# A change to a kernel

A Trainium2 kernel in raw Bass. Each change is traced through the code before it is run; then its result is given, and at the end why.

## The inputs

From the reference program:

~~~python
D_MODEL = 1024
BATCH = 1
SEQ = 1024
DEPTH = 2
PLE_DIM = 256
MIX_WIDTH = D_MODEL
N_EVEN = (DEPTH + 1) // 2
N_ODD = DEPTH // 2
DEEPNORM_ALPHA = (2.0 * DEPTH) ** 0.25
DEEPNORM_BETA = (8.0 * DEPTH) ** -0.25
LN_EPS = 1e-5
RMS_EPS = 1e-6
DN_HEADS = 4
DN_DK = 128
DN_DV = 128
DN_WIDTH = DN_HEADS * DN_DV
DN_QKV = 2 * DN_HEADS * DN_DK + DN_WIDTH
DN_AB = 4 * DN_HEADS
DN_CONV = 5
DN_CHUNK = 64
RK_HEADS = 8
RK_HEAD = 64
RK_WIDTH = RK_HEADS * RK_HEAD
RK_DECAY_LORA = 64
RK_ICLR_LORA = 64
RK_SHIFT = 3 * RK_WIDTH + 2 * RK_DECAY_LORA + RK_ICLR_LORA
RK_GN_EPS = 64e-5
EVEN_SPLITS = [DN_QKV, DN_QKV + DN_AB, DN_QKV + DN_AB + DN_WIDTH, DN_QKV + DN_AB + DN_WIDTH + RK_SHIFT]
EVEN_IN = DN_QKV + DN_AB + DN_WIDTH + RK_SHIFT + RK_WIDTH
RK_SPLITS = [RK_WIDTH, 2 * RK_WIDTH, 3 * RK_WIDTH, 3 * RK_WIDTH + RK_DECAY_LORA, 3 * RK_WIDTH + 2 * RK_DECAY_LORA]
HY_WIDTH = MIX_WIDTH
HY_ORDER = 2
HY_SHORT = 3
HY_EMB = 33
HY_FILTER_WIDTH = 64
HY_TARGET = 1e-2
def setup_inputs(seed=0):
    out = dict(first_inputs(seed))
    for name, value in second_inputs(seed + 1).items():
        if name != "x":
            out[name + "_2"] = value
    return out
def setup_inputs(seed=0):
    import zlib
    import numpy as np
    out = dict(_drawn_inputs(seed))
    spreads = {}
    factors = {'dn_norm': 8.0,
     'rk_w2': 8.0,
     'rk_a0': 8.0,
     'rk_a2': 2.967,
     'rk_k_k': 8.0,
     'rk_k_a': 8.0,
     'rk_r_k': 4.063,
     'rk_ln_w': 8.0,
     'rk_ln_b': 8.0,
     'hy_conv_b': 8.0,
     'hy_ffn_w1': 5.451,
     'hy_ffn_b1': 8.0,
     'hy_ffn_w2': 5.875,
     'hy_ffn_b2': 8.0,
     'hy_ffn_w3': 5.767,
     'hy_ffn_b3': 8.0,
     'hy_ffn_freq': 8.0,
     'hy_ffn_out': 5.511,
     'hy_deltas': 8.0,
     'ple_norm': 4.399,
     'ada_b_2': 3.422,
     'norm1_gain_2': 8.0,
     'mla_q_a_gain_2': 8.0,
     'mla_w_q_b_2': 3.943,
     'mla_kv_a_gain_2': 8.0,
     'mla_q_gain_2': 8.0,
     'mla_k_gain_2': 8.0,
     'nsa_q_gain_2': 8.0,
     'nsa_kc_gain_2': 8.0,
     'nsa_ks_gain_2': 8.0,
     'nsa_kw_gain_2': 8.0,
     'cmp_pos_k_2': 8.0,
     'cmp_w1_k_2': 5.369,
     'cmp_w2_k_2': 5.106,
     'cmp_pos_v_2': 8.0,
     'norm2_gain_2': 8.0}
    for name, (base, spread) in spreads.items():
        noise = np.random.default_rng([zlib.crc32(name.encode()), seed]).standard_normal(out[name].shape)
        drawn = base * np.exp(spread * noise) if base else spread * noise
        out[name] = jnp.asarray(drawn.astype(out[name].dtype))
    for name, factor in factors.items():
        out[name] = (out[name] * factor).astype(out[name].dtype)
    return out
~~~

## The kernel

This version passes the check below. Parts that the changes do not touch are left out, as marked.

~~~python
from contextlib import ExitStack
import numpy as np
import concourse.bass as bass
from concourse import mybir
F32 = mybir.dt.float32
I32 = mybir.dt.int32
F32R = mybir.dt.float32r
BF16 = mybir.dt.bfloat16
ALU = mybir.AluOpType
ACT = mybir.ActivationFunctionType
AX = mybir.AxisListType
ds = bass.ds
T = 1024
D = 1024
P = 128
H2 = 512
LN_EPS = 1e-5
RMS_EPS = 1e-6
# ... lines 19 to 30 left out
    def sb(self, name, shape, dt=F32):
        return self.ctx.enter_context(self.nc.sbuf_tensor(f"{self.tag}_{name}", shape, dt))
    def sb2(self, name, shape):
        with self.nc.sbuf_tensor(f"{self.tag}_{name}_plain", shape, F32) as plain:
            pass
        return plain, self.sb(name, shape)
    def ps(self, name, shape, dt=F32):
        return self.ctx.enter_context(self.nc.psum_tensor(f"{self.tag}_{name}", shape, dt))
    def sem(self, name):
        self.sems.append(self.nc.alloc_semaphore(name=f"{self.tag}_{name}"))
        return self.sems[-1]
    def sem2(self, name):
        return [self.sem(f"{name}{u}") for u in range(2)]
# ... lines 44 to 51 left out
    def __init__(self, nc, name, tiles, split=False):
# ... lines 53 to 63 left out
    def free(self):
        self.ctx.close()
class Chain:
    def __init__(self, eng, sem, base=0):
        self.eng, self.sem, self.base, self.n = eng, sem, base, 0
    def __call__(self, ins):
        ins.then_inc(self.sem, 1)
        self.n += 1
        self.eng.wait_ge(self.sem, self.base + self.n)
def carry(eng, sem):
    eng.sem_inc(sem, 1)
def upper(dve, hi, x):
    return dve.tensor_copy(hi.bitcast(F32R), x)
def lower(dve, lo, x, hi):
    return dve.tensor_tensor(lo.bitcast(F32R), x, hi, ALU.subtract)
def parts(w, x):
    r = lambda t: t.bitcast(F32R)
    return [(r(w[a]), r(x[b])) for a, b in ((0, 0), (0, 1), (1, 0))]
class Weights:
    def __init__(self, st, kt, wt, split):
        self.kt, self.wt, self.split = kt, wt, split
        self.raw = st.sb("w", [P, 2, kt, P])
        if split:
            self.hi, self.lo = st.sb("w_hi", [P, 2, kt, P]), st.sb("w_lo", [P, 2, kt, P])
            self.upper_done, self.lower_done = st.sem2("w_upper"), st.sem2("w_lower")
        self.w_in = st.sem2("w_in")
    def load(self, sp, i, u, prod, per):
        if self.split:
            sp.wait_ge(self.lower_done[u], i)
        else:
            sp.wait_ge(prod[u], per * i)
        sp.dma_start(self.raw[:, u, :, :], self.wt(2 * i + u)).then_inc(self.w_in[u], 16)
    def divide(self, dve, i, u, prod, per):
        dve.wait_ge(self.w_in[u], 16 * i + 16)
        dve.wait_ge(prod[u], per * i)
        raw, hi, lo = (t[:, u, :, :].rearrange("p k m -> p (k m)") for t in (self.raw, self.hi, self.lo))
        upper(dve, hi, raw).then_inc(self.upper_done[u], 1)
        dve.wait_ge(self.upper_done[u], i + 1)
        lower(dve, lo, raw, hi).then_inc(self.lower_done[u], 1)
# ... lines 103 to 111 left out
def rows(ap, r, n=P):
    return ap[ds(r, n), :]
# ... lines 114 to 131 left out
        self.a, self.dst, self.lo, self.count = a, dst, lo, hi - lo
        self.part = 0 if lo == 0 else 1
        self.c, self.silu_c, self.b, self.g, self.one = (st.sb("mod_" + n, [P, m]) for n, m in (
            ("c", 8), ("silu", 8), ("bias", 48), ("gains", 16), ("one", 1)))
        self.w = st.sb("mod_w", [P, self.NB, 8, P])
        self.acc = st.sb("mod_acc", [P, hi - lo, P])
        self.mod = st.sb("mod", [P, 64])
        self.ps = st.ps("mod_ps", [P, H2])
        self.const_in, self.one_set, self.silu_done, self.w_in, self.added, self.prod, self.vec, self.stored = (
            st.sem("mod_" + n) for n in ("const_in", "one_set", "silu_done", "w_in", "added", "prod", "vec", "stored"))
# ... lines 142 to 152 left out
        for lo, n in ((self.lo, self.count), (48 + 8 * self.part, 8)):
# ... lines 154 to 167 left out
        ch = Chain(dve, self.added, self.KT * i)
# ... lines 169 to 183 left out
        ch = Chain(dve, self.vec)
# ... lines 185 to 193 left out
        self.a, self.consts, self.dst = a, c, dst
        self.pi = st.sb("rope_int", [P, T], I32)
        self.pf, self.n, self.z = (st.sb("rope_" + x, [P, T]) for x in ("pos", "n", "z"))
        self.cols = st.sb("rope_cols", [P, 4, 3])
        self.const_in, self.vec, self.done, self.stored, self.float_pos = (
            st.sem("rope_" + x) for x in ("const_in", "vec", "done", "stored", "float_pos"))
# ... lines 200 to 210 left out
        ch = Chain(dve, self.vec, 9 * i)
        col = lambda j: self.cols[:, ds(i, 1), j:j + 1].rearrange("p a b -> p (a b)")
# ... lines 213 to 218 left out
        for part in (PI_1, PI_2, PI_3):
# ... lines 220 to 265 left out
def linear(nc, tag, srcs, kt, wt, nt, dst, kind="copy", side=(), side_row=(0, 0), col=None, width=T,
           alpha=1.0, beside=None, split=True, unroll=False):
# ... lines 268 to 278 left out
            his, los = ([st.sb(f"{part}{n}", [P, kt, width]) for n in range(len(srcs))] for part in ("x_hi", "x_lo"))
# ... lines 280 to 290 left out
        scale = st.sb("scale", [P, nt]) if col is not None else None
        ps = st.ps("ps", [P, 2, halves, H2])
        src_in, col_in = [st.sem(f"src_in{k}") for k in range(0 if kept_in else kt)], st.sem("col_in")
        side_in, prod, func, mid_done, out_ready, stored = (
            st.sem2(n) for n in ("side_in", "prod", "func", "mid_done", "out_ready", "stored"))
# ... lines 296 to 309 left out
        with nc.Block(no_gpsimd_drain=True) as block:
# ... lines 311 to 414 left out
                def _(pool):
                    each(pool, nt // 2, lambda i: extra.gpsimd_turn(pool, i))
# ... lines 417 to 448 left out
def norm(nc, tag, src, kt, dst, scale, bias, eps, average, centre=False, gains=None):
# ... lines 450 to 456 left out
        rinv = st.sb("rinv", [P, T])
        avg = st.sb("avg", [P, P])
# ... lines 459 to 462 left out
        pm = st.ps("mean", [P, 2, H2])
        pv = st.ps("var", [P, 2, H2])
        const_in, mean_done, centred, squared, sq_used, root, inv, scaled = (
            st.sem(n) for n in ("const_in", "mean_done", "centred", "squared", "sq_used", "root", "inv", "scaled"))
        x_in = [st.sem(f"x_in{k}") for k in range(0 if kept_in else kt)]
        out_ready, stored, upper_done, lower_done = (
            st.sem(n) for n in ("out_ready", "stored", "upper_done", "lower_done"))
        consts = 1 + (len(gains) if gains is not None else 0)
        flat = lambda t: t[:, :, :].rearrange("p h t -> p (h t)")
        with nc.Block(no_gpsimd_drain=True) as block:
# ... lines 473 to 541 left out
def linear_conv(nc, tag, x, wt, nt, taps, w, dst, bias=False, silu=False, l2=None, shift=False,
                beside=None, fill=None):
    pad = taps // 2
    cols = taps + (1 if bias else 0)
# ... lines 546 to 549 left out
            raw = st.sb("raw", [P, 8, T])
# ... lines 551 to 554 left out
        wc = st.sb("taps", [P, nt, cols])
# ... lines 556 to 559 left out
            ps = st.ps("ps", [P, 2, 2, H2])
        pp = st.ps("product", [P, 2, 2, H2])
        const_in, edges, mid_w = (st.sem(n) for n in ("const_in", "edges", "mid_w"))
        prod, pre_in, tap, silu_done, squared, summed, plus_eps, root, inv, out_ready, stored = (
            st.sem2(n) for n in ("prod", "pre_in", "tap", "silu_done", "squared", "summed", "plus_eps", "root",
                                 "inv", "out_ready", "stored"))
# ... lines 566 to 568 left out
        flat = lambda t: t.rearrange("p h t -> p (h t)")
# ... lines 570 to 578 left out
        with nc.Block(no_gpsimd_drain=True) as block:
# ... lines 580 to 716 left out
            def _(pool):
                with pool.Fori(0, turns) as i:
                    extra.gpsimd_turn(pool, i)
                    for u in range(2):
                        pool.wait_ge(ready[u], per * i + per)
                        pool.dma_start(rows(dst, (2 * i + u) * P), last[:, u, :]).then_inc(stored[u], 16)
                for u in range(2):
                    pool.wait_ge(stored[u], 16 * turns)
# ... lines 725 to 728 left out
def delta_net(nc, tag, qkv, ab, a_log, dt_bias, consts, dst):
# ... lines 730 to 732 left out
    NH = 4
# ... lines 734 to 742 left out
        first = [st.ps(f"first{d}", [P, NH, P]) for d in range(2)]
        second = [st.ps(f"second{d}", [P, NH, P]) for d in range(2)]
        const_in, gate, gate_act, gate_t, zeroed = (
            st.sem(n) for n in ("const_in", "gate", "gate_act", "gate_t", "zeroed"))
# ... lines 747 to 755 left out
        at, x, xt, ys = ([st.sb(f"{n}{d}", [P, NH, RH]) for d in range(2)] for n in ("at", "x", "xt", "ys"))
# ... lines 757 to 760 left out
        block = lambda e: slice(RH * e, RH * e + RH)
# ... lines 762 to 770 left out
        with nc.Block(no_gpsimd_drain=True) as block_:
# ... lines 772 to 1266 left out
RH = 64
RPAIRS = 4
RCH = T // RH
def front(nc, tag, x, fill, wt, a, c, qkv, s_rk, gates, decayed, shared, last_decay):
    C = float(np.exp(-0.5))
    HT = H2
    NB, HB = T // P, HT // P
# ... lines 1274 to 1279 left out
    kind = [k for k, _ in order]
    source = [{"q": 0, "v": 8, "s": 12, "g": 26}[k] + i for k, i in order]
    at = {t: n for n, t in enumerate(order)}
# ... lines 1283 to 1295 left out
    with Stage(nc, tag) as st:
        raw_w, w_hi, w_lo = (st.sb(n, [P, 2, 8, P]) for n in ("w", "w_hi", "w_lo"))
        raw = st.sb("raw", [P, 8, T])
# ... lines 1299 to 1304 left out
        cw = st.sb("cols", [P, RPAIRS, 5])
# ... lines 1306 to 1315 left out
        pp = st.ps("product", [P, 2, 2, H2])
        spread, unit_spread_ps, unit, sums = (st.ps("spread", [P, HB, P]), st.ps("unit_spread", [P, HB, P]), st.ps("unit", [P, HB, P]),
                                              st.ps("sums", [P, H2]))
        w_in = st.sem2("w_in")
        x_in = [st.sem(f"x_in{k}") for k in range(8)]
        taps_in, const_in, fixed, edges, mid_w, w_upper, w_lower, upper_x, lower_x, prod, taken, tap = (
            st.sem(n) for n in ("taps_in", "const_in", "fixed", "edges", "mid_w", "w_upper", "w_lower", "upper_x", "lower_x",
                                "prod", "taken", "tap"))
        silu_done, squared, l2_summed, l2_root, l2_inv, l2_spread, l2_out = (
            st.sem(n) for n in ("silu_done", "squared", "l2_summed", "l2_root", "l2_inv", "l2_spread", "l2_out"))
# ... lines 1326 to 1334 left out
        HC = HT // RH
# ... lines 1336 to 1345 left out
                def load(n):
                    if n >= 2:
                        sp.wait_ge(w_lower, n - 1)
                    sp.dma_start(raw_w[:, n % 2, :, :], wt(source[n])).then_inc(w_in[n % 2], 16)
# ... lines 1350 to 1596 left out
                def divide(n):
                    u = n % 2
                    whole = lambda t: t[:, u, :, :].rearrange("p k m -> p (k m)")
                    dve.wait_ge(w_in[u], 16 * (n // 2) + 16)
                    dve.wait_ge(prod, max(n - 1, 0))
                    upper(dve, whole(w_hi), whole(raw_w)).then_inc(w_upper, 1)
                    dve.wait_ge(w_upper, n + 1)
                    lower(dve, whole(w_lo), whole(raw_w), whole(w_hi)).then_inc(w_lower, 1)
# ... lines 1605 to 1731 left out
def rwkv(nc, tag, decayed, shared, last_decay, consts, early, yk, early_in, prefetch):
# ... lines 1733 to 1735 left out
    GT = GROUP * RH
# ... lines 1737 to 1773 left out
                def load(q):
                    for d in range(2):
                        if q >= 2:
                            sp.wait_ge(per[d]["y_out"], GROUP * (q - 1))
                        at = GT * (q if d == 0 else RCH // GROUP - 1 - q)
                        split = lambda x: x.rearrange("n (k p) t -> p (n k) t", p=P)[:, :, at:at + GT]
                        to = given[d][q % 2].rearrange("p n k t -> p (n k) t")
                        sp.dma_start(to[:, 0:24, :], split(decayed[d])).then_inc(per[d][f"in{q % 2}"], 16)
                        sp.dma_start(to[:, 24:28, :], split(shared[2:3])).then_inc(per[d][f"in{q % 2}"], 16)
# ... lines 1783 to 1791 left out
            def _(pool):
                pool.wait_ge(const_in, 64)
                for i in range(RCH):
                    for d in range(2):
                        pool.wait_ge(per[d]["aa_ready"], i + 1)
                        pool.wait_ge(per[d]["y_done"], i * LV)
                        pool.tensor_tensor(off[d][:, 1:, :, :],
                                           turns[d][i % 2]["aa"][:, first, :].unsqueeze(1).to_broadcast([P, LV - 1, RPAIRS, RH]),
                                           masks[:, d, 1:, :].unsqueeze(2).to_broadcast([P, LV - 1, RPAIRS, RH]),
                                           ALU.mult).then_inc(per[d]["off_rest"], 1)
# ... lines 1802 to 2001 left out
def mixer_outputs(nc, tag, mix, early, yk, early_in, early_count, gates, shared, c, dn_cols, rk_cols):
    order = ("d0", "d1", "r0", "d2", "r1", "d3", "r2", "r3")
    NT, NB = len(order), T // P
# ... lines 2005 to 2223 left out
def hyena_project(nc, tag, x, fill, wt, w, dst, a, c, pm, inv_norm):
    NT, TAPS, HW = 24, 3, 64
# ... lines 2226 to 2285 left out
                def load(n):
                    if n >= 2:
                        pool.wait_ge(w_lower[n % 2], n // 2)
                    pool.dma_start(raw_w[:, n % 2, :, :], wt(n)).then_inc(w_in[n % 2], 16)
# ... lines 2290 to 2397 left out
                def divide(n):
                    u = n % 2
                    whole = lambda t: t[:, u, :, :].rearrange("p k m -> p (k m)")
                    dve.wait_ge(w_in[u], 16 * (n // 2) + 16)
                    dve.wait_ge(prod, max(n - 1, 0))
                    upper(dve, whole(w_hi), whole(raw_w)).then_inc(w_upper[u], 1)
                    dve.wait_ge(w_upper[u], n // 2 + 1)
                    lower(dve, whole(w_lo), whole(raw_w), whole(w_hi)).then_inc(w_lower[u], 1)
# ... lines 2406 to 2496 left out
            def _(dve):
                with dve.Fori(0, 4) as i:
                    for u in range(2):
                        dve.wait_ge(turned[u], i + 1)
                        dve.wait_ge(stored[u], 16 * i)
                        dve.tensor_copy(o[:, u, :, :], ps[:, u, :, :]).then_inc(copied[u], 1)
            @block.scalar
            def _(act):
                with act.Fori(0, 4) as i:
                    for u in range(2):
                        act.wait_ge(copied[u], i + 1)
                        act.dma_start(dst.rearrange("(j p) c -> p j c", p=P)[:, :, ds((2 * i + u) * P, P)],
                                      o[:, u, :, :]).then_inc(stored[u], 16)
                for u in range(2):
                    act.wait_ge(stored[u], 64)
# ... lines 2512 to 2819 left out
SCALE_M, SCALE_N = 96 ** -0.5, 64 ** -0.5
# ... lines 2821 to 2844 left out
def projections(nc, tag, hn, a, c, mod, rope, outs):
# ... lines 2846 to 2866 left out
    MB, MOD_LO, MOD_N = 2, 16, 32
# ... lines 2868 to 2911 left out
                def load(s):
                    n, (kind, i) = turn_of[s], SLOTS[s]
                    sp.wait_ge(lower_done, n)
                    src = a["w_q_b"][i] if kind == "qb" else a["w_in2"][W_TILE[kind][i]]
                    sp.dma_start(raw[:, 0:depth(s), :], src).then_inc(w_in, 16)
# ... lines 2917 to 3310 left out
def compress(nc, tag, k_src, v_src, a, c, table, kc_dst, vc_dst):
    N2 = 2 * NCMP
    with Stage(nc, tag) as st:
# ... lines 3314 to 3325 left out
        const_in, kv_in, h_mm, pos_out, silu_done, k_mm, vec, sq_done, summed, rooted, turned, v_mm, v_out, stored = (
# ... lines 3327 to 3376 left out
            def _(act):
                for n in range(4):
                    act.wait_ge(pos_out, n + 1)
                    act.activation(hid[:, n, :], ph[:, n, 0:N2], ACT.Silu, bias=pc[:, n:n + 1]).then_inc(silu_done, 1)
                act.wait_ge(vec, 1)
                act.activation(sq[:, :], kc[:, :], ACT.Square).then_inc(sq_done, 1)
                act.wait_ge(vec, 2)
                act.activation(r[:, :], r[:, :], ACT.Sqrt).then_inc(rooted, 1)
# ... lines 3385 to 3439 left out
            def _(pool):
                with pool.Fori(0, QB) as i:
                    pool.wait_ge(p_c, i + 1)
                    pool.dma_start(pct_dst[:, ds(i, 1)].rearrange("g a n m -> n (g a) m"),
                                   pt[:, :, :].rearrange("n (g h) t -> n g (h t)", g=2)).then_inc(stored, 16)
                    carry(pool, sp_carried)
                    pool.wait_ge(vec, NV * (i + 1))
                    pool.dma_start(sel_dst[:, :, ds(i, 1), :].rearrange("g p a n -> p (g a) n"), sel[:, :, :]).then_inc(stored, 16)
                pool.wait_ge(stored, 32 * QB)
# ... lines 3449 to 3472 left out
            def _(act):
                with act.Fori(0, QB) as n:
                    act.wait_ge(vec, NV * n + 3)
                    act.activation(e[:, :, :], s[:, :, :], ACT.Exp, scale=SCALE_N).then_inc(expd, 1)
                    act.wait_ge(sum_t, n + 1)
                    act.activation(st_[:, :, :], pst[:, 0:2, :], ACT.Copy).then_inc(sum_c, 1)
                    act.wait_ge(p_t, n + 1)
                    act.wait_ge(stored, 32 * n)
                    act.activation(pt[:, :, :], ppt[:, :, :], ACT.Copy).then_inc(p_c, 1)
# ... lines 3482 to 3515 left out
def attention(nc, tag, loops, turns, scale, bufs, loads, dst, build=None, consts=()):
# ... lines 3517 to 3536 left out
    half = len(heads) // 2
# ... lines 3538 to 3651 left out
def nsa_attention(nc, tag, qn, ksw, vs, vw, sel, pct, vc, gates, c, dst):
# ... lines 3653 to 3655 left out
    NS = len(flat)
# ... lines 3657 to 3677 left out
    with Stage(nc, tag) as st:
# ... lines 3679 to 3700 left out
        st_done, expd, pv_done, inv, gated, sel_read, win_read, summed, f_turned, f_copied, stored = (st.sem(n) for n in (
# ... lines 3702 to 3705 left out
        with nc.Block(no_gpsimd_drain=True) as block:
# ... lines 3707 to 3719 left out
            def _(sp):
                heads = qn.rearrange("(h d) t -> d h t", d=64)
                for g in range(2):
                    for h in range(2):
                        cols = slice(h * H2, h * H2 + H2)
                        for lo in (0, 64):
                            sp.dma_start(q[g][lo:lo + 64, :, cols], heads[:, 4 * g:4 * g + 4, cols]).then_inc(qk_in[g][h], 16)
                            for x in range(2):
                                src = ksw[x * P + 64 * g:x * P + 64 * g + 64, cols]
                                sp.dma_start(k[g][x][lo:lo + 64, cols], src).then_inc(qk_in[g][h], 16)
                for g in range(2):
                    for h in range(2):
                        cols = slice(h * H2, h * H2 + H2)
                        sp.wait_ge(f_copied, QB * g + 4 * h + 4)
                        out = dst[g * 256:g * 256 + 256].rearrange("(p c) t -> c p t", c=P)[:, :, cols]
                        sp.dma_start(out, ob[g][:, :, cols]).then_inc(stored, 16)
                sp.wait_ge(stored, 64)
            @block.tensor
            def _(pe):
# ... lines 3739 to 3803 left out
                def turn_back(u):
# ... lines 3805 to 3807 left out
                    pe.wait_ge(summed, u + 1)
                    for p in range(2):
                        cols = slice(p * P, p * P + P)
# ... lines 3811 to 3838 left out
            def _(dve):
# ... lines 3840 to 3855 left out
                def row_maxima(u, chunks):
# ... lines 3857 to 3859 left out
                    part = lambda n: y[:, :, 16 + n:20 + n:3].rearrange("p r k -> p k r")
# ... lines 3861 to 3868 left out
                    dve.tensor_scalar(part(0), mx[:, :, :], -1.0, None, ALU.mult).then_inc(m_hi, 1)
                    dve.wait_ge(m_hi, u + 1)
                    dve.scalar_tensor_tensor(rest[:, :, :], mx[:, :, :], -1.0, part(0), ALU.mult, ALU.subtract).then_inc(m_rest, 1)
                    dve.wait_ge(m_rest, u + 1)
                    dve.tensor_copy(part(1), rest[:, :, :]).then_inc(m_mid, 1)
                    dve.wait_ge(m_mid, u + 1)
                    dve.tensor_tensor(part(2), rest[:, :, :], part(1), ALU.subtract).then_inc(m_ready, 1)
                def normalise(u, x, s):
# ... lines 3877 to 3880 left out
                    dve.reciprocal(rs[:, x, :].unsqueeze(2), sums(x)[:, :, 64:65]).then_inc(inv, 1)
                    dve.wait_ge(inv, n + 1)
                    dve.tensor_tensor(rs[:, x, :].unsqueeze(2), rs[:, x, :].unsqueeze(2), gate, ALU.mult).then_inc(gated, 1)
                    dve.wait_ge(gated, n + 1)
# ... lines 3885 to 3888 left out
                    else:
# ... lines 3890 to 3892 left out
                        dve.tensor_tensor(comb[:, u % 2, :, :], comb[:, u % 2, :, :], wpart[:, :, :],
                                          ALU.add).then_inc(summed, 1)
# ... lines 3895 to 3900 left out
                dve.tensor_copy(maskt[:, :, :, :], masks[:, 2:4, :].unsqueeze(2).to_broadcast([P, 2, 4, P])).then_inc(made, 1)
# ... lines 3902 to 3919 left out
            def _(act):
                def copy_maxima(u):
# ... lines 3922 to 3924 left out
                    act.activation(mt[:, u % 2, :], ps[0:32, 0, :], ACT.Copy).then_inc(m_copied, 1)
                def copy_back(u):
                    g, b, _, _, _ = units[u]
                    act.wait_ge(f_turned, u + 1)
                    act.activation(ob[g][:, :, b * P:(b + 1) * P], ps[:, 0, 0:2 * P].rearrange("p (h t) -> p h t", t=P),
                                   ACT.Copy).then_inc(f_copied, 1)
                copy_maxima(0)
                for s in range(NS + 2):
                    if s < NS:
# ... lines 3934 to 3936 left out
                        act.activation(pt[:, s % 3, 0:len(step), :], pst[:, 2 * (s % 2):2 * (s % 2) + len(step), :], ACT.Exp,
                                       scale=SCALE_N).then_inc(expd, 1)
                        if last and u + 1 < NU:
                            copy_maxima(u + 1)
                    for u in range(NU):
                        if last_step[u] + 2 == s or (s == NS + 1 and last_step[u] + 2 > s):
                            copy_back(u)
def mla_attention(nc, tag, qm, km, vm, c, dst):
    HL = 4
    with Stage(nc, tag) as st:
        q, k = st.sb("q", [96, HL, T]), st.sb("k", [96, HL, T])
        v = st.sb("v", [P, QB, 64 * HL])
        causal = st.sb("causal", [P, T])
        def loads(i):
            heads = lambda x: x.rearrange("(h d) t -> d h t", d=P)[0:96, ds(i * HL, HL), :]
            return [(q[:, :, :], heads(qm)), (k[:, :, :], heads(km)),
                    (v[:, :, :], vm.rearrange("(b p) c -> p b c", p=P)[:, :, ds(i * 64 * HL, 64 * HL)])]
        turns = []
        for h in range(HL):
            for b in range(QB):
                piece = (k[:, h, 0:(b + 1) * P], causal[:, (QB - 1 - b) * P:], (lambda j, h=h: v[:, j, 64 * h:64 * h + 64]),
                         None, (b + 1) * P)
# ... lines 3959 to 3964 stand in the diff
    col = np.zeros((P, 4, 3), f)
    col[:, 0:2, 0] = np.tile(inv(32), 8)[:, None]
    for h in range(2):
        col[64 * h:64 * h + 16, 2:4, 0] = np.tile(inv(16), 2)[:, None]
    row = np.arange(P)
    col[:, 1, 0] *= np.where(row % 32 < 16, -1, 1)
    col[:, 3, 0] *= np.where(row % 16 < 8, -1, 1)
    col[:, 0::2, 1], col[:, 0::2, 2] = 0.25, 0.25 * TWO_PI
    def turned(rows_, starts, half):
        m = np.zeros((rows_, rows_), f)
        for s in starts:
            for j in range(half):
                m[s + half + j, s + j] = 1.0
                m[s + j, s + half + j] = 1.0
# ... lines 3979 to 4005 left out
def attention_layout(a):
    g = lambda n: np.asarray(a[n + "_2"])[0]
    cols = lambda v: np.asarray(v).reshape(-1, P).T
# ... lines 4009 to 4013 left out
    parts = np.split(w, np.cumsum([768, 256, 32, 512, 128, 128, 128, 128, 128, 128, 24, 1024]), axis=1)
# ... lines 4015 to 4036 left out
    o["w_down"] = wt(g("ffn_w_down"))
    return o
def second_block(nc, a, c, dram, h, mod, rope, out):
    w = lambda name: (lambda n: a[name][ds(n, 1)].rearrange("a p k m -> (a p) k m"))
    hn = Kept(nc, "hn", 8, split=True)
    norm(nc, "n1", h, 8, hn, None, None, RMS_EPS, c["avg1024"], gains=(mod[:, 48:56], mod[:, 0:8]))
    kv_raw, merge, vm = dram("kv_raw", 256, T), dram("merge", 2 * D, T), dram("vm", T, 512)
    qm, km, qn, ksw = dram("qm", D, T), dram("km", D, T), dram("qn", 512, T), dram("ksw", 256, T)
    vs, vw, gates = dram("vs", T, P), dram("vw", T, P), dram("gates", T, 24)
    projections(nc, "win", hn, a, c, mod, rope, {"kc": kv_raw[0:P], "vc": kv_raw[P:2 * P], "merge": merge, "vm": vm, "qm": qm,
                                                 "km": km, "qn": qn, "ksw": ksw, "vs": vs, "vw": vw, "gates": gates})
    hn.free()
    kc, vc = dram("kc", 64, 2 * NCMP), dram("vc", NCMP, 2, 64)
    compress(nc, "cmp", kv_raw[0:P], kv_raw[P:2 * P], a, c, rope[2:4], kc, vc)
    pct, sel = dram("pct", 2, QB, NCMP, 4 * P), dram("sel", 2, P, QB, 16)
    nsa_select(nc, "sel", qn, kc, gates, c, pct, sel)
# ... lines 4053 to 4072 stand in the diff
    for l in range(7):
        same = (i >> (l + 1)) == (j >> (l + 1))
        m[0, l] = same & ((i >> l) & 1 == 1) & ((j >> l) & 1 == 0)
        m[1, l] = same & ((i >> l) & 1 == 0) & ((j >> l) & 1 == 1)
    return m
def constants():
    f = np.float32
    j, i = np.meshgrid(np.arange(P), np.arange(P), indexing="ij")
    c = {"ident": np.eye(P, dtype=f), "avg1024": np.full((P, P), 1 / 1024, f), "avg128": np.full((P, P), 1 / 128, f),
         "ones128": np.ones((P, P), f)}
# ... lines 4083 to 4098 left out
def first_layout(a):
    cols = lambda v: np.asarray(v).reshape(-1, P).T
# ... lines 4101 to 4112 left out
    dn = g("dn_norm").reshape(P, 1, 1)
# ... lines 4114 to 4140 left out
def build(nc, a, out):
    c = {k[2:]: v for k, v in a.items() if k.startswith("c_")}
    def dram(name, *shape):
        return nc.dram_tensor(f"s_{name}", shape, F32, kind="Internal").ap()
    mod, rope = dram("mod", P, 64), dram("rope", 4, P, T)
    h = first_block(nc, a, c, dram, mod, rope)
    second_block(nc, a, c, dram, h, mod, rope, out)
def first_block(nc, a, c, dram, mod, rope):
# ... lines 4149 to 4151 left out
    with nc.sbuf_tensor("last_decay", [P, 2, RPAIRS, RCH], F32) as last_decay:
# ... lines 4153 to 4168 left out
def block_end(nc, a, c, dram, n, x, mix, held=None):
    KT = 8
    wt = lambda name, m: a[f"{name}{n}"][ds(m, 1)].rearrange("a p k m -> (a p) k m")
    h = dram(f"h{n}", D, T)
    with Stage(nc, f"be{n}") as st:
        avg, ident = st.sb("avg", [P, P]), st.sb("ident", [P, P])
        ln_g, ln_b, ple_g = (st.sb(m, [P, KT]) for m in ("ln_g", "ln_b", "ple_g"))
        hi, lo = (mix.hi, mix.lo) if held else (st.sb(m, [P, KT, T]) for m in ("hi", "lo"))
        if held:
            res, e, side, sq = (held.t[:, lo_:lo_ + n_, :] for lo_, n_ in ((0, KT), (KT, KT), (2 * KT, 2), (2 * KT + 2, 2)))
            acc = held.tile_at(2 * KT + 4)
        else:
            res, e = (st.sb(m, [P, KT, T]) for m in ("res", "e"))
            side, sq, acc = st.sb("side", [P, 2, T]), st.sb("sq", [P, 2, T]), st.sb("acc", [P, T])
        X0 = 0 if held else KT
        w, w_hi, w_lo = (st.sb(m, [P, 2, KT, P]) for m in ("w", "w_hi", "w_lo"))
        p_hi, p_lo = (st.sb(m, [P, 2, T]) for m in ("p_hi", "p_lo"))
        small = st.sb("small", [P, 32])
        ps, pm = st.ps("ps", [P, 2, 2, H2]), st.ps("pm", [P, 2, H2])
# ... lines 4188 to 4190 left out
        w_in, side_in, stored = (st.sem2(m) for m in ("w_in", "side_in", "stored"))
# ... lines 4192 to 4201 left out
        with nc.Block(no_gpsimd_drain=True) as block:
            @block.sync
            def _(sp):
                def load(g):
                    if g >= 2:
                        sp.wait_ge(w_lower, g - 1)
                    name = ("w_out", "ple_w", "ple_gate")[g // 8]
                    sp.dma_start(w[:, g % 2, 0:depth(g), :], wt(name, g % 8)).then_inc(w_in[g % 2], 16)
                def load_side(m):
                    if m >= 2:
                        sp.wait_ge(wo_out, m - 1)
                    sp.dma_start(side[:, m % 2, :], rows(x, m * P)).then_inc(side_in[m % 2], 16)
# ... lines 4214 to 4217 left out
                sp.dma_start(avg[:, :], c["avg1024"]).then_inc(avg_in, 16)
# ... lines 4219 to 4225 left out
                for m in range(8):
                    sp.wait_ge(h_ready, m + 1)
                    sp.dma_start(rows(h, m * P), side[:, m % 2, :]).then_inc(stored[m % 2], 16)
# ... lines 4229 to 4233 left out
            def _(pe):
                def product(g, after=None):
# ... lines 4236 to 4239 left out
                    elif 10 <= g < 18:
                        pe.wait_ge(e_out, g - 9)
                        pe.wait_ge(squared, g - 9 if g < 12 else g - 1)
# ... lines 4243 to 4246 left out
                    for k in range(depth(g)):
# ... lines 4248 to 4252 left out
                        for half in range(2):
                            part = slice(half * H2, (half + 1) * H2)
# ... lines 4255 to 4261 left out
                def add_squares(q, out, first, last):
                    pe.wait_ge(squared, q + 1)
# ... lines 4264 to 4276 left out
                pe.wait_ge(summed, 7)
# ... lines 4278 to 4344 left out
            def _(dve):
                def divide(g):
                    u = g % 2
                    dve.wait_ge(w_in[u], 16 * (g // 2) + 16)
                    if g >= 2:
                        dve.wait_ge(prod, g - 1)
                    raw, top, low = (t[:, u, 0:depth(g), :].rearrange("p k m -> p (k m)") for t in (w, w_hi, w_lo))
                    upper(dve, top, raw).then_inc(w_upper, 1)
                    dve.wait_ge(w_upper, g + 1)
                    lower(dve, low, raw, top).then_inc(w_lower, 1)
# ... lines 4355 to 4423 left out
~~~

## The check

Each version is built for the chip and then run in the instruction-level simulator with its race detector on. The run must end, and the outputs must be finite and agree with the reference within bounds. A version can fail by a data race, a semaphore race, a deadlock, NaN or inf, wrong values, a read of memory that it has not written, or a refusal by the build. The simulator fills memory that was never written with NaN and refuses most reads of bytes that still belong to an earlier tile.

## Change 1, to the kernel above

~~~diff
--- before.py
+++ after.py
@@ -3959,6 +3959,296 @@
                 turns.append((q[:, h, b * P:(b + 1) * P], [piece], None, h if b == QB - 1 else None, b))
         attention(nc, tag, 8 // HL, turns, SCALE_M, {"stage": st, "ident": c["ident"]}, loads, dst,
                   consts=[(causal[:, :], c["causal"])])
+def closing(nc, tag, o_mla, o_nsa, merge, h, x2, low, out, a, c, mod):
+    SLOTS = [("mg", n) for n in range(16)] + [("wo", n) for n in range(8)]
+    for part in range(2):
+        SLOTS += [("gu", 22 * part + n) for n in range(22)] + [("dn", 8 * part + n) for n in range(8)]
+    NS = len(SLOTS)
+    at = {x: s for s, x in enumerate(SLOTS)}
+    deep = lambda s: {"mg": 4, "wo": 8, "gu": 8, "dn": 11}[SLOTS[s][0]]
+    gus = lambda s: sum(kind == "gu" for kind, _ in SLOTS[0:s])
+    G_WO, G_SH, G_DN, G_N2 = 0, 8, 16, 24
+    with Stage(nc, tag) as st:
+        raw = st.sb("w", [P, 16, P])
+        w_hi, w_lo = st.sb("w_hi", [P, 2, 11, P]), st.sb("w_lo", [P, 2, 11, P])
+        x_hi, x_lo = st.sb("x_hi", [P, 8, T]), st.sb("x_lo", [P, 8, T])
+        (o_raw, f_hi), f_lo = st.sb2("f_hi", [P, 11, T]), st.sb("f_lo", [P, 11, T])
+        side, ya, yb = (st.sb(n, [P, 2, T]) for n in ("side", "ya", "yb"))
+        cols = st.sb("cols", [P, 32])
+        avg, one, bias = st.sb("avg", [P, P]), st.sb("one", [P, 1]), st.sb("bias", [P, 2])
+        rinv = side[:, 1, :]
+        taps = ya[:, 1, :].rearrange("p (k m) -> p k m", k=8)
+        pp = st.ps("product", [P, 2, 2, H2])
+        pm, pbias = st.ps("mean", [P, 2, H2]), st.ps("bias_ps", [P, H2])
+        flat = lambda t: t.rearrange("p h t -> p (h t)")
+        product = lambda s: flat(pp[:, s % 2, :, :])
+        const_in, one_set, upper_done, lower_done, prod, evac = (
+            st.sem(n) for n in ("const_in", "one_set", "upper_done", "lower_done", "prod", "evac"))
+        w_in, side_in, dn_side_in = st.sem2("w_in"), st.sem2("side_in"), st.sem("dn_side_in")
+        o_in = [st.sem(f"o_in{n}") for n in range(8)]
+        o_hi_done, o_lo_done, sig_done, gated, mg_sum, f_hi_done, f_lo_done = (
+            st.sem(n) for n in ("o_hi_done", "o_lo_done", "sig_done", "gated", "mg_sum", "f_hi_done", "f_lo_done"))
+        x2_made, x_hi_done, x_lo_done, squared, summed, root, inv = (
+            st.sem(n) for n in ("x2_made", "x_hi_done", "x_lo_done", "squared", "summed", "root", "inv"))
+        x2_stored, dn_stored = st.sem2("x2_stored"), st.sem2("dn_stored")
+        tapped, tap_sum, tap_done, bias_mm, bias_in, scaled, up_scaled, silu_done, ff_made, dn_made = (
+            st.sem(n) for n in ("tapped", "tap_sum", "tap_done", "bias_mm", "bias_in", "scaled", "up_scaled", "silu_done", "ff_made", "dn_made"))
+        raw_of = lambda s: raw[:, 0:11, :] if deep(s) == 11 else raw[:, 8 * (s % 2):8 * (s % 2) + deep(s), :]
+        with nc.Block(no_gpsimd_drain=True) as block:
+            @block.sync
+            def _(sp):
+                def load(s):
+                    kind, n = SLOTS[s]
+                    alone = deep(s) == 11 or (s >= 1 and deep(s - 1) == 11)
+                    sp.wait_ge(lower_done, s if alone else max(s - 1, 0))
+                    sp.wait_ge(tapped, gus(s) if alone else gus(max(s - 1, 0)))
+                    src = {"mg": lambda: a["w_o2"][n], "wo": lambda: a["w_out2"][n], "gu": lambda: a["w_gu"][n],
+                           "dn": lambda: a["w_down"][n % 8][:, 11 * (n // 8):11 * (n // 8) + 11, :]}[kind]()
+                    sp.dma_start(raw_of(s), src).then_inc(w_in[s % 2], 16)
+                def load_side(s):
+                    kind, n = SLOTS[s]
+                    if kind == "mg":
+                        sp.wait_ge(sig_done, max(n - 1, 0))
+                        src, u = rows(merge, D * (n % 2) + P * (n // 2)), n % 2
+                    elif kind == "wo":
+                        sp.wait_ge(sig_done, min(15 + n, 16))
+                        sp.wait_ge(x2_made, max(n - 1, 0))
+                        src, u = rows(h, P * n), n % 2
+                    elif kind == "dn":
+                        if n < 8:
+                            sp.wait_ge(x2_made, 8)
+                            for v in range(2):
+                                sp.wait_ge(x2_stored[v], 64)
+                        else:
+                            sp.wait_ge(dn_stored[n % 2], 16 * ((n - 8) // 2 + 1))
+                        sp.wait_ge(inv, 1)
+                        sp.wait_ge(dn_made, n)
+                        src, u = rows(x2 if n < 8 else low, P * (n % 8)), 0
+                    else:
+                        return
+                    sp.dma_start(side[:, u, :], src).then_inc(dn_side_in if kind == "dn" else side_in[u], 16)
+                load(0)
+                for n in range(8):
+                    sp.dma_start(o_raw[:, n, :], rows((o_mla, o_nsa)[n // 4], P * (n % 4))).then_inc(o_in[n], 16)
+                    if n == 3:
+                        load(1)
+                load_side(0)
+                load_side(1)
+                for x_, y_ in ((cols[:, 0:8], mod[:, 16:24]), (cols[:, 8:16], mod[:, 24:32]), (cols[:, 16:24], mod[:, 40:48]),
+                               (cols[:, 24:32], mod[:, 56:64]), (avg[:, :], c["avg1024"])):
+                    sp.dma_start(x_, y_).then_inc(const_in, 16)
+                for s in range(2, NS):
+                    load(s)
+                    load_side(s)
+                for u in range(2):
+                    sp.wait_ge(dn_stored[u], 16 * 8)
+            @block.tensor
+            def _(pe):
+                def sum_squares(n):
+                    pe.wait_ge(const_in, 80)
+                    pe.wait_ge(squared, n + 1)
+                    for h_ in range(2):
+                        mm = pe.matmul(pm[:, h_, :], avg[:, :], ya[:, n % 2, h_ * H2:(h_ + 1) * H2], start=(n == 0), stop=(n == 7))
+                    mm.then_inc(summed, 1)
+                def shift(s):
+                    n = SLOTS[s][1]
+                    pe.wait_ge(one_set, 1)
+                    pe.wait_ge(tap_done, n + 1)
+                    pe.wait_ge(bias_in, n)
+                    pe.matmul(pbias[:, n % 2:n % 2 + 1], taps[:, 0, :], one[:, :], start=True, stop=True).then_inc(bias_mm, 1)
+                for s, (kind, n) in enumerate(SLOTS):
+                    pe.wait_ge(lower_done, s + 1)
+                    if s >= 2:
+                        pe.wait_ge(evac, s - 1)
+                    hi, lo = (x_hi, x_lo) if kind in ("mg", "gu") else (f_hi, f_lo)
+                    first = 4 * (n % 2) if kind == "mg" else 0
+                    for k in range(deep(s)):
+                        if kind == "mg" and n < 2:
+                            pe.wait_ge(o_lo_done, first + k + 1)
+                        elif kind == "wo" and n == 0:
+                            pe.wait_ge(f_lo_done, k + 1)
+                        elif kind == "gu" and n == 0:
+                            pe.wait_ge(x_lo_done, k + 1)
+                        elif kind == "dn" and n % 8 == 0:
+                            pe.wait_ge(f_lo_done, 8 + 11 * (n // 8) + k + 1)
+                        if k == 4 and kind == "wo" and n >= 1:
+                            sum_squares(n - 1)
+                        if k == 2 and (kind, n) == ("gu", 0):
+                            sum_squares(7)
+                        if k == 6 and kind == "gu":
+                            shift(s)
+                        for h_ in range(2):
+                            half = slice(h_ * H2, (h_ + 1) * H2)
+                            pairs = parts((w_hi[:, s % 2, k, :], w_lo[:, s % 2, k, :]), (hi[:, first + k, half], lo[:, first + k, half]))
+                            for m, (l, b) in enumerate(pairs):
+                                mm = pe.matmul(pp[:, s % 2, h_, :], l, b, start=(k == 0 and m == 0),
+                                               stop=(k == deep(s) - 1 and m == 2))
+                    mm.then_inc(prod, 1)
+            @block.scalar
+            def _(act):
+                def sigmoid(n):
+                    act.wait_ge(side_in[n % 2], 16 * (n // 2 + 1))
+                    act.wait_ge(gated, max(n - 1, 0))
+                    act.activation(ya[:, n % 2, :], side[:, n % 2, :], ACT.Sigmoid).then_inc(sig_done, 1)
+                for n in range(8):
+                    act.wait_ge(o_in[n], 16)
+                    act.activation(x_hi[:, n, :].bitcast(F32R), o_raw[:, n, :], ACT.Copy).then_inc(o_hi_done, 1)
+                sigmoid(0)
+                sigmoid(1)
+                for s, (kind, n) in enumerate(SLOTS):
+                    if kind == "mg" and n % 2 == 1:
+                        act.wait_ge(mg_sum, n // 2 + 1)
+                        act.wait_ge(o_lo_done, 8)
+                        act.activation(f_hi[:, n // 2, :].bitcast(F32R), yb[:, 0, :], ACT.Copy).then_inc(f_hi_done, 1)
+                        if n < 15:
+                            sigmoid(n + 1)
+                            sigmoid(n + 2)
+                    elif kind == "wo":
+                        if n == 0:
+                            act.wait_ge(const_in, 80)
+                            act.wait_ge(gated, 16)
+                        act.wait_ge(x2_made, n + 1)
+                        act.activation(x_hi[:, n, :].bitcast(F32R), yb[:, n % 2, :], ACT.Identity,
+                                       scale=cols[:, G_N2 + n:G_N2 + n + 1], bias=0.0).then_inc(x_hi_done, 1)
+                        act.wait_ge(summed, max(n - 1, 0))
+                        act.activation(ya[:, n % 2, :], yb[:, n % 2, :], ACT.Square).then_inc(squared, 1)
+                        if n == 7:
+                            act.wait_ge(root, 1)
+                            act.activation(side[:, 0, :], side[:, 0, :], ACT.Sqrt).then_inc(root, 1)
+                    elif kind == "gu" and n % 2 == 0:
+                        act.wait_ge(scaled, n // 2 + 1)
+                        act.wait_ge(bias_in, n + 1)
+                        act.activation(ya[:, 0, :], ya[:, 0, :], ACT.Silu, bias=bias[:, 0:1]).then_inc(silu_done, 1)
+                    elif kind == "gu":
+                        m = n // 2
+                        act.wait_ge(ff_made, m + 1)
+                        act.activation(f_hi[:, m % 11, :].bitcast(F32R), yb[:, m % 2, :], ACT.Copy).then_inc(f_hi_done, 1)
+            @block.vector
+            def _(dve):
+                def divide(s):
+                    if s >= NS:
+                        return
+                    k = deep(s)
+                    flat_ = lambda t: t.rearrange("p k m -> p (k m)")
+                    hi, lo, whole = flat_(w_hi[:, s % 2, 0:k, :]), flat_(w_lo[:, s % 2, 0:k, :]), flat_(raw_of(s))
+                    dve.wait_ge(w_in[s % 2], 16 * (s // 2 + 1))
+                    dve.wait_ge(prod, max(s - 1, 0))
+                    upper(dve, hi, whole).then_inc(upper_done, 1)
+                    dve.wait_ge(upper_done, s + 1)
+                    lower(dve, lo, whole, hi).then_inc(lower_done, 1)
+                def lower_f(m, tile, src):
+                    dve.wait_ge(f_hi_done, m + 1)
+                    lower(dve, f_lo[:, tile, :], src, f_hi[:, tile, :]).then_inc(f_lo_done, 1)
+                def take_shift(n):
+                    dve.wait_ge(bias_mm, n + 1)
+                    if n >= 2:
+                        dve.wait_ge(silu_done if n % 2 == 0 else ff_made, n // 2)
+                    dve.tensor_copy(bias[:, n % 2:n % 2 + 1], pbias[:, n % 2:n % 2 + 1]).then_inc(bias_in, 1)
+                dve.memset(one[:, :], 1.0).then_inc(one_set, 1)
+                divide(0)
+                for n in range(8):
+                    dve.wait_ge(o_hi_done, n + 1)
+                    lower(dve, x_lo[:, n, :], o_raw[:, n, :], x_hi[:, n, :]).then_inc(o_lo_done, 1)
+                    if n == 3:
+                        divide(1)
+                for s, (kind, n) in enumerate(SLOTS):
+                    dve.wait_ge(prod, s + 1)
+                    if kind == "mg":
+                        dve.wait_ge(sig_done, n + 1)
+                        dve.tensor_tensor(yb[:, n % 2, :], ya[:, n % 2, :], product(s), ALU.mult).then_inc(gated, 1)
+                        dve.wait_ge(gated, n + 1)
+                        dve.sem_inc(evac, 1)
+                        if n % 2 == 1:
+                            dve.tensor_tensor(yb[:, 0, :], yb[:, 0, :], yb[:, 1, :], ALU.add).then_inc(mg_sum, 1)
+                        divide(s + 2)
+                        if n % 2 == 1:
+                            lower_f(n // 2, n // 2, yb[:, 0, :])
+                            dve.wait_ge(f_lo_done, n // 2 + 1)
+                    elif kind == "wo":
+                        if n == 0:
+                            dve.wait_ge(const_in, 80)
+                        dve.wait_ge(side_in[n % 2], 16 * (9 + n // 2))
+                        if n >= 2:
+                            dve.wait_ge(squared, n - 1)
+                            dve.wait_ge(x_lo_done, n - 1)
+                            dve.wait_ge(x2_stored[n % 2], 16 * (n // 2))
+                        dve.scalar_tensor_tensor(yb[:, n % 2, :], product(s), cols[:, G_WO + n:G_WO + n + 1], side[:, n % 2, :],
+                                                 ALU.mult, ALU.add).then_inc(x2_made, 1)
+                        dve.wait_ge(x2_made, n + 1)
+                        dve.sem_inc(evac, 1)
+                        divide(s + 2)
+                        dve.wait_ge(x_hi_done, n + 1)
+                        dve.scalar_tensor_tensor(x_lo[:, n, :].bitcast(F32R), yb[:, n % 2, :], cols[:, G_N2 + n:G_N2 + n + 1],
+                                                 x_hi[:, n, :], ALU.mult, ALU.subtract).then_inc(x_lo_done, 1)
+                        if n == 7:
+                            dve.wait_ge(summed, 8)
+                            dve.tensor_scalar(side[:, 0, :], flat(pm[:, :, :]), RMS_EPS, None, ALU.add).then_inc(root, 1)
+                            dve.wait_ge(root, 2)
+                            dve.reciprocal(rinv, side[:, 0, :]).then_inc(inv, 1)
+                            dve.wait_ge(inv, 1)
+                            for u in range(2):
+                                dve.wait_ge(x2_stored[u], 64)
+                    elif kind == "gu" and n % 2 == 0:
+                        dve.wait_ge(ff_made, n // 2)
+                        dve.tensor_tensor(ya[:, 0, :], product(s), rinv, ALU.mult).then_inc(scaled, 1)
+                        dve.wait_ge(scaled, n // 2 + 1)
+                        dve.sem_inc(evac, 1)
+                        take_shift(n)
+                        divide(s + 2)
+                    elif kind == "gu":
+                        m = n // 2
+                        if m == 11:
+                            for u in range(2):
+                                dve.wait_ge(dn_stored[u], 64)
+                        dve.tensor_tensor(yb[:, m % 2, :], product(s), rinv, ALU.mult).then_inc(up_scaled, 1)
+                        dve.wait_ge(up_scaled, m + 1)
+                        dve.sem_inc(evac, 1)
+                        take_shift(n)
+                        dve.wait_ge(bias_in, n + 1)
+                        dve.wait_ge(silu_done, m + 1)
+                        dve.scalar_tensor_tensor(yb[:, m % 2, :], yb[:, m % 2, :], bias[:, 1:2], ya[:, 0, :],
+                                                 ALU.add, ALU.mult).then_inc(ff_made, 1)
+                        divide(s + 2)
+                        lower_f(8 + m, m % 11, yb[:, m % 2, :])
+                    else:
+                        dve.wait_ge(dn_side_in, 16 * (n + 1))
+                        if n == 0:
+                            dve.wait_ge(f_lo_done, 8 + 11)
+                        elif n == 8:
+                            dve.wait_ge(f_lo_done, 8 + 22)
+                        if n >= 2:
+                            dve.wait_ge(dn_stored[n % 2], 16 * (n // 2))
+                        dve.scalar_tensor_tensor(yb[:, n % 2, :], product(s), cols[:, G_DN + n % 8:G_DN + n % 8 + 1], side[:, 0, :],
+                                                 ALU.mult, ALU.add).then_inc(dn_made, 1)
+                        dve.wait_ge(dn_made, n + 1)
+                        dve.sem_inc(evac, 1)
+                        divide(s + 2)
+            @block.gpsimd
+            def _(pool):
+                def tap(s):
+                    n = SLOTS[s][1]
+                    if n == 0:
+                        pool.wait_ge(const_in, 80)
+                        pool.wait_ge(summed, 8)
+                    pool.wait_ge(w_in[s % 2], 16 * (s // 2 + 1))
+                    pool.wait_ge(bias_mm, n)
+                    by_row = cols[:, G_SH:G_SH + 8].unsqueeze(2).to_broadcast([P, 8, P])
+                    pool.tensor_tensor(taps, raw_of(s), by_row, ALU.mult).then_inc(tapped, 1)
+                    pool.wait_ge(tapped, n + 1)
+                    ch = Chain(pool, tap_sum, 2 * n)
+                    ch(pool.tensor_tensor(taps[:, 0:4, :], taps[:, 0:4, :], taps[:, 4:8, :], ALU.add))
+                    ch(pool.tensor_tensor(taps[:, 0:2, :], taps[:, 0:2, :], taps[:, 2:4, :], ALU.add))
+                    pool.tensor_tensor(taps[:, 0, :], taps[:, 0, :], taps[:, 1, :], ALU.add).then_inc(tap_done, 1)
+                for s, (kind, n) in enumerate(SLOTS):
+                    if kind == "wo":
+                        pool.wait_ge(x2_made, n + 1)
+                        pool.dma_start(rows(x2, P * n), yb[:, n % 2, :]).then_inc(x2_stored[n % 2], 16)
+                    if s + 1 < NS and SLOTS[s + 1][0] == "gu":
+                        tap(s + 1)
+                    if kind == "dn":
+                        pool.wait_ge(dn_made, n + 1)
+                        dst = low if n < 8 else out
+                        pool.dma_start(rows(dst, P * (n % 8)), yb[:, n % 2, :]).then_inc(dn_stored[n % 2], 16)
 def second_constants():
     f = np.float32
     inv = lambda dim: (f(ROPE_THETA) ** (-np.arange(0, dim, 2, dtype=f) / f(dim))).astype(f)
@@ -4053,20 +4343,8 @@
     o_nsa, o_mla = dram("o_nsa", 512, T), dram("o_mla", 512, T)
     nsa_attention(nc, "nsa", qn, ksw, vs, vw, sel, pct, vc, gates, c, o_nsa)
     mla_attention(nc, "mla", qm, km, vm, c, o_mla)
-    x2, mg = dram("x2", D, T), Kept(nc, "mg", 8)
-    linear(nc, "mg", [o_mla, o_nsa], 4, w("w_o2"), 16, mg, kind="merge", side=[merge], side_row=(0, D))
-    linear(nc, "wo", [mg], 8, w("w_out2"), 8, x2, kind="gres", side=[h], col=mod[:, 16:24])
-    mg.free()
-    ff = dram("ff", 22 * P, T)
-    h2 = Kept(nc, "h2", 8, split=True)
-    norm(nc, "n2", x2, 8, h2, None, None, RMS_EPS, c["avg1024"], gains=(mod[:, 56:64], mod[:, 24:32]))
-    linear(nc, "gu", [h2], 8, w("w_gu"), 44, ff, kind="silu_mul")
-    h2.free()
-    low = dram("low", D, T)
-    for n, (side, to) in enumerate(((x2, low), (low, out))):
-        wh = lambda m, n=n: a["w_down"][ds(m, 1), :, 11 * n:11 * n + 11, :].rearrange("a p k m -> (a p) k m")
-        linear(nc, f"dn{n + 2}", [ff[11 * P * n:11 * P * (n + 1)]], 11, wh, 8, to, kind="gres", side=[side],
-               col=mod[:, 40:48])
+    x2, low = dram("x2", D, T), dram("low", D, T)
+    closing(nc, "tail", o_mla, o_nsa, merge, h, x2, low, out, a, c, mod)
 def level_masks():
     j, i = np.meshgrid(np.arange(P), np.arange(P), indexing="ij")
     m = np.zeros((2, 7, P, P), np.float32)
~~~

### Trace

1. Hunks in order.
 - Hunk 1 adds `closing`, 84 slots: 16 mg, 8 wo, then twice 22 gu + 8 dn. New SBUF: `raw`, `w_hi/w_lo`, `x_hi/x_lo`, `o_raw` over `f_hi`, `f_lo`, `side`, `ya`, `yb`, `cols`, `avg`, `one`, `bias`. Views: `rinv` = `side[:,1]`, `taps` = `ya[:,1]`. PSUM: `pp`, `pm`, `pbias`. Semaphores on all five engines.
 - Hunk 2 replaces the linear/norm/linear stages by one call, and drops `ff` and the Kept tiles.

2. Space, bytes per partition: raw 8192; w_hi + w_lo 2 x 11264 = 22528; x 2 x 32768 = 65536; f 2 x 45056 = 90112; side, ya, yb 24576; cols 128; avg 512; one + bias 12. Sum 211596. The Trainium skill puts usable SBUF at about 208 KiB, 212992, so about 1396 remain. `sb2` frees `plain` before taking `f_hi`, so that pair counts once. Other live tiles are not visible; `hn.free()` is printed. PSUM: 4 + 2 + 1 = 7 of 8 banks.

3. Raw slots. `load(s)` waits `lower_done >= s-1`, so slot s-2 is split. s=2 needs 1. s=46 (deep 11, `raw[:,0:11]` crossing both halves) is `alone` and needs 46, plus `tapped >= gus(46)=22`. s=54 follows a deep slot and needs 54. s=55 needs 54, which covers slot 53. Gpsimd's taps of slots up to s-2 are covered by `gus(s-1)`. Two loads on one `w_in[u]` are never in flight together, since lower(s-2) has already waited on the earlier one.

4. Could `divide(s+2)` in slot s block? Its load sits behind `load_side(s+1)`.
 - mg slot 3: `load_side(4)` waits `sig_done` 3, sigmoid(2), issued by ACT after the slot 1 copy: met.
 - Slot 15: `load_side(16)` waits 15: met by sigmoids 0..14.
 - Slot 44 (gu 20): load(46) wants 22 taps; tap 21 needs `bias_mm` 21, already seen by `take_shift(20)`.
 - Slot 45: load(47) follows `load_side(46)`, which waits `x2_made` 8, stores 64, `inv` 1, `dn_made` 0: all past.
 - Slot 52 (dn 6): load(54) follows `load_side(53)`, `dn_made` 7, incremented earlier in slot 52. No cycle.

5. The wo-to-gu seam. In slot 23 DVE waits `summed` 8. PE reaches `sum_squares(7)` at k=2 of slot 24, needing `lower_done` 25 (divide(24) ran in slot 22), `evac` 23, `x_lo_done` 3 and `squared` 8. DVE issued x_lo for n=7 before waiting, and ACT issues the square before its `root` wait. tap(24) waits `summed` 8; PE wants `tap_done` 1 only at k=6, after k=2. It closes by `if k == 2 and (kind, n) == ("gu", 0)`.

6. Does `taps` collide with squares in `ya[:,1]`? The last reader is sum_squares(7); `pool.wait_ge(summed, 8)` holds tap 0. Later taps wait `bias_mm` n, so the previous shift matmul has read them. In-place sums are chained by `tap_sum` at base 2n. All tap operands are SBUF, legal for gpsimd.

7. `o_raw` aliases `f_hi`. ACT's first write to `f_hi` waits `o_lo_done` 8, after every DVE read; ACT's own reads led to those counts. PE reads of `f` in wo end before `ff_made` 1 (prod of gu 1), and dn part 1 reads end before gu 23's product. x_hi is rewritten only after `x2_made`, which follows a wo product and hence every mg matmul.

8. `side`. mg loads wait `sig_done` n-1; wo n=0 waits 15 and n=1 waits 16, freeing the proper half; n >= 2 waits `x2_made` n-1. Counts: 8 mg loads per half, then `16*(9 + n//2)`. The root in half 0 and rinv in half 1 follow `x2_made` 8. dn loads use half 0 only, after `inv` 1, each behind `dn_made` n; `dn_side_in` therefore has one DMA in flight.

9. `yb`.
 - mg: the add follows `gated` n+1, and the next overwrite follows `f_lo_done`.
 - wo n >= 2: `squared` n-1, `x_lo_done` n-1 and the store count all precede it.
 - dn: n=0 waits `f_lo_done` 19; n >= 2 waits `dn_stored` 16*(n//2); m=11 waits 64 on both.
 - gu m=2 overwrites `yb[:,0]`, read by lower_f for m=0. Is that ordered? ACT's read is, by `f_hi_done`. The DVE read has no direct `f_lo_done` wait, but both are on DVE, a strict FIFO, and DVE has since waited on completion of later own instructions such as `scaled` 2. An earlier instruction on this engine is then done, though no direct count states it.

10. PSUM. PE slot s waits `evac` s-1, so slot s-2, which owns those two banks, is drained; `evac` is raised only after DVE's completion wait. `pbias` shares a bank over two columns, but shift n waits `bias_in` n and the copy waits `bias_mm` n+1, so PE and DVE never overlap there. pm, pp and pbias are separate banks, so an interposed `start` clears nothing that is still accumulating. Each DVE instruction has one PSUM tensor.

11. `bias`. Column 0 is rewritten after `silu_done` n//2, column 1 after `ff_made` n//2. Silu waits `bias_in` n+1; the final multiply waits both `bias_in` and `silu_done`. `ya[:,0]` is rewritten after `ff_made` n//2.

12. Values. Column scaling by rinv commutes with the matmul: W·(gain·x)·rinv + W·shift. The gain is `mod[:,56:64]` and the shift `mod[:,24:32]`, as in the removed norm. `G_WO` reads 16:24 and `G_DN` 40:48, as before. Even mg takes tiles 0..3 (o_mla) with merge rows from 0, odd takes o_nsa with rows from D. Even gu is gated by Silu and odd is multiplied; removed `silu_mul` internals are left out, but the layout is consistent. All hi/lo tiles are written as F32R before PE reads them so.

13. DRAM and tail. x2 is read after both counts reach 64. `low` row n-8 is read after 16*((n-8)//2+1) on its own parity. SP ends on 128 per parity, 8 stores each.

14. Forecast: no fault was found. The riskiest new accesses are gpsimd's `taps` over `ya[:,1]`, closed by `pool.wait_ge(summed, 8)`, and the gu reuse of `yb`, closed only by DVE order plus later completion waits. The space margin is thin but positive. A pass is expected, with a data race the main alternative.

Verdict before the run: it passes the check (chance of passing: 77 in 100).

### Result

The version passed the check. It also gave the right result on a Trainium2 chip.

## Why change 1 passed

A near version failed with a data race:

~~~text
PsumBankConflict: PSUM bank conflict (core 0): PE WRITE(tail_bias_ps) and the earlier DVE READ(tail_bias_ps) both use PSUM bank 6, partitions 0-31, and nothing orders them: the earlier instruction is DVE instruction #3522 and engine PE is only synchronized with DVE instructions through #3518.
Prior Instruction I-44158 : DVE TensorCopy wait:S[tail_bias_mm]>=1 out=[dt.float32@tail_bias_set:[[2, 128], [1, 1]]] in=[dt.float32@tail_bias_ps_set:[[512, 128], [1, 1]]]  update:S[tail_bias_in]++1
[cut]
~~~

From that version to this one:

~~~diff
--- before.py
+++ after.py
@@ -4055,5 +4055,5 @@
                     pe.wait_ge(one_set, 1)
                     pe.wait_ge(tap_done, n + 1)
-                    pe.wait_ge(bias_in, max(n - 1, 0))
+                    pe.wait_ge(bias_in, n)
                     pe.matmul(pbias[:, n % 2:n % 2 + 1], taps[:, 0, :], one[:, :], start=True, stop=True).then_inc(bias_mm, 1)
                 for s, (kind, n) in enumerate(SLOTS):
~~~

The easiest place to break is the one PSUM bank of `pbias`: its two columns alternate by `n % 2`, so PE can write one column while DVE reads the other. Different columns do not help, because the Trainium skill's PSUM page makes two engines collide per bank and quadrant, whatever the address.

Two lines close it. `take_shift(n)` waits `bias_mm` n+1 before its `tensor_copy`, and `shift` waits `pe.wait_ge(bias_in, n)`, so all n earlier copies have finished before matmul n writes.

The near version had `pe.wait_ge(bias_in, max(n - 1, 0))`. There shift 1 waits for 0 copies. The message's prior instruction is the DVE TensorCopy with `wait:S[tail_bias_mm]>=1` that increments `tail_bias_in`: the copy of shift 0. The PE write to `tail_bias_ps` is then likely shift 1, whose id is cut. `evac` does not order it: slot 25 only needs `evac` 24, and in slot 24 DVE raises `evac` to 25 before `take_shift(0)` anyway. That wait protected the column, not the bank.

The trace in hindsight. The forecast was right. Step 10 decided it: "shift n waits `bias_in` n and the copy waits `bias_mm` n+1", which is exactly the pair that the near version broke.

Step 9 stands: no wait on `f_lo_done` lies between the DVE read of `yb[:,0]` for m=0 and its overwrite at m=2, since the next such wait is at dn n=0. FIFO issue alone does not give completion; what orders the two is DVE's waits on its own later instructions, such as `scaled` 2, and the passing run raised no race there.

Step 13's 8 stores per parity, 128, recounts. Step 2's 211596 bytes recounts. Step 12 rested partly on the left-out `silu_mul`; the matching outputs settle its layout.

To carry over. When a double-buffered PSUM result is narrowed to columns of one bank, check that the writer waits for every earlier read of that bank by the other engine, not only for the read of its own column.
